# A change to a kernel

A Trainium2 kernel in Tile. Each change is traced through the code before it is run; then its result is given, and at the end why.

## The inputs

From the reference program:

~~~python
D_MODEL = 1024
BATCH = 1
SEQ = 1024
DEPTH = 2
DEC_BATCH = 8
DEC_SEQ = 4
PAST_LEN = 8192
PAGE_SIZE = 128
N_A_LAYERS = DEPTH // 2
N_B_LAYERS = DEPTH - N_A_LAYERS
GROUP_SIZE = 16
N_GROUPS = D_MODEL // GROUP_SIZE
STATE_N = 64
HEAD_DIM = 64
N_HEADS = D_MODEL // HEAD_DIM
N_KV_HEADS = 4
Q_PER_KV = N_HEADS // N_KV_HEADS
WINDOW = 128
D_FF = 4 * D_MODEL
EPS = 1e-6
DT_MIN = 1e-3
DT_MAX = 1e-1
F32 = jnp.float32
kernel_name = "yoco_s5_swa_sink_decoder_step"
_drawn_inputs = setup_inputs
def setup_inputs(seed: int = 0) -> dict:
    key = jax.random.key(seed)
    ks = jax.random.split(key, 32)
    def nrm(k, shape, scale):
        return jax.random.normal(k, shape, F32) * scale
    n_idx = jnp.arange(STATE_N, dtype=F32)
    a_shape = (N_A_LAYERS, N_GROUPS, STATE_N)
    return {
        "x_prompt": nrm(ks[0], (BATCH, SEQ, D_MODEL), 1.0),
        "x_sample": nrm(ks[1], (DEC_BATCH, DEC_SEQ, D_MODEL), 1.0),
        "state_ssm_re": nrm(ks[2], (N_A_LAYERS, DEC_BATCH, N_GROUPS, STATE_N), 0.5),
        "state_ssm_im": nrm(ks[3], (N_A_LAYERS, DEC_BATCH, N_GROUPS, STATE_N), 0.5),
        "cache_k": nrm(ks[4], (DEC_BATCH, WINDOW, N_KV_HEADS, HEAD_DIM), 1.0),
        "cache_v": nrm(ks[5], (DEC_BATCH, WINDOW, N_KV_HEADS, HEAD_DIM), 1.0),
        "norm_mix": 1.0 + nrm(ks[6], (DEPTH, D_MODEL), 0.02),
        "norm_ffn": 1.0 + nrm(ks[7], (DEPTH, D_MODEL), 0.02),
        "ssm_a_re": -0.5 + nrm(ks[8], a_shape, 0.01),
        "ssm_a_im": math.pi * n_idx + nrm(ks[9], a_shape, 0.01),
        "ssm_log_dt": jax.random.uniform(ks[10], (N_A_LAYERS, N_GROUPS), F32,
                                         minval=math.log(DT_MIN), maxval=math.log(DT_MAX)),
        "ssm_b_re": nrm(ks[11], (N_A_LAYERS, N_GROUPS, STATE_N, GROUP_SIZE), (2 * GROUP_SIZE) ** -0.5),
        "ssm_b_im": nrm(ks[12], (N_A_LAYERS, N_GROUPS, STATE_N, GROUP_SIZE), (2 * GROUP_SIZE) ** -0.5),
        "ssm_c_re": nrm(ks[13], (N_A_LAYERS, N_GROUPS, GROUP_SIZE, STATE_N), (2 * STATE_N) ** -0.5),
        "ssm_c_im": nrm(ks[14], (N_A_LAYERS, N_GROUPS, GROUP_SIZE, STATE_N), (2 * STATE_N) ** -0.5),
        "ssm_d": nrm(ks[15], (N_A_LAYERS, D_MODEL), 0.5),
        "ssm_w_glu": nrm(ks[16], (N_A_LAYERS, D_MODEL, 2 * D_MODEL), D_MODEL ** -0.5),
        "kv_norm": 1.0 + nrm(ks[17], (D_MODEL,), 0.02),
        "w_kv": nrm(ks[18], (D_MODEL, 2 * N_KV_HEADS * HEAD_DIM), D_MODEL ** -0.5),
        "k_norm": 1.0 + nrm(ks[19], (HEAD_DIM,), 0.02),
        "w_q": nrm(ks[20], (N_B_LAYERS, D_MODEL, N_HEADS * HEAD_DIM), D_MODEL ** -0.5),
        "q_norm": 1.0 + nrm(ks[21], (N_B_LAYERS, HEAD_DIM), 0.02),
        "attn_sinks": nrm(ks[22], (N_B_LAYERS, N_HEADS), 0.5),
        "w_o": nrm(ks[23], (N_B_LAYERS, N_HEADS * HEAD_DIM, D_MODEL), (N_HEADS * HEAD_DIM) ** -0.5),
        "w_up": nrm(ks[24], (DEPTH, D_MODEL, D_FF), D_MODEL ** -0.5),
        "w_down": nrm(ks[25], (DEPTH, D_FF, D_MODEL), D_FF ** -0.5),
    }
def setup_inputs(seed=0):
    import zlib
    import numpy as np
    out = dict(_drawn_inputs(seed))
    spreads = {}
    factors = {'ssm_a_re': 14.255, 'kv_norm': 2.865, 'k_norm': 2.827, 'q_norm': 8.0, 'attn_sinks': 8.0}
    for name, (base, spread) in spreads.items():
        noise = np.random.default_rng([zlib.crc32(name.encode()), seed]).standard_normal(out[name].shape)
        drawn = base * np.exp(spread * noise) if base else spread * noise
        out[name] = __import__('jax').numpy.asarray(drawn.astype(out[name].dtype))
    for name, factor in factors.items():
        out[name] = (out[name] * factor).astype(out[name].dtype)
    return out
~~~

## The kernel

This version passes the check below. Parts that the changes do not touch are left out, as marked.

~~~python
import math
from contextlib import ExitStack
import numpy as np
from concourse import mybir
import concourse.bass as bass
F=mybir.dt.float32; R=mybir.dt.float32r; I32=mybir.dt.int32
AF=mybir.ActivationFunctionType; OP=mybir.AluOpType
P=128; D=1024; NT=1056; NB=352; KT=8; DFF=4096; EPS=1e-6
G=64; LC=8; NCH=128
SLOT=2176
TOK=[128*j for j in range(8)]+[NT-P]
NEG=-1e30
SLOPES=[float(2.0**(-8.0*(h+1)/16)) for h in range(16)]
def host_consts():
    p=np.arange(128)
    c=np.zeros((128,128+16+128+2+4+8),np.float32)
    c[:,:128]=np.eye(128)
    c[:,128:144]=(p[:,None]%16==np.arange(16)[None])
    c[0,144:144+64]=1; c[1,144+64:144+128]=1
    c[:,272]=p<64; c[:,273]=p>=64
    hq=p%32
    for v in range(4): c[:,274+v]=np.where(hq<16,np.array(SLOPES,np.float32)[4*v+np.minimum(hq,15)//4],1.0)
# ... lines 23 to 26 left out
    nd=np.where((d>=0)&(d<128),-d,NEG).astype(np.float32)
    q=3-hq%4; ok=(hq<16)[:,None]
    d=q[:,None]+128-p[None]
    ns=np.zeros((128,192),np.float32)
    ns[:,:128]=np.where(ok,np.where((d>=0)&(d<128),-d,NEG),0)
    c2=np.arange(32); kq,kb=3-c2//8,c2%8
    for f in range(2):
        d=q[:,None]-kq[None]; same=kb[None]==(p//32+4*f)[:,None]
        ns[:,128+32*f:160+32*f]=np.where(ok,np.where(same&(d>=0),-d,NEG),0)
    sel=np.zeros((16,512),np.float32)
    for v in range(4):
# ... lines 38 to 40 left out
class Core:
    def __init__(self, ctx, tc, I, consts):
        self.tc=tc; self.nc=nc=tc.nc; self.ctx=ctx; self.I=I
        g=self.g=ctx.enter_context(tc.tile_pool(name="g",bufs=1))
        self.pools=ExitStack(); ctx.enter_context(self.pools)
        self.dp=ctx.enter_context(tc.tile_pool(name="dp",bufs=1,space=bass.MemoryType.DRAM))
        ctx.enter_context(tc.manual_schedule())
        self.x=[g.tile([P,NT],F,name=f"x{i}") for i in range(KT)]
        self.nsm=0
        self.small=g.tile([P,248],F,name="small")
        self.C=consts
        self.cst=g.tile([P,286],F,name="cst"); nc.sync.dma_start(self.cst,consts['cst'])
# ... lines 53 to 58 left out
        self.gcol=g.tile([P,48],F,name="gcol")
        self.ex=g.tile([P,1216],F,name="ex"); self.ex2=g.tile([P,848],F,name="ex2")
        self.accs=g.tile([P,2*NT],F,name="accs"); self.acc=self.accs[:,0:NT]; self.sqx=self.accs[:,NT:2*NT]
        self.new_rt()
        self.cs=g.tile([P,32],F,name="cs")
        nc.vector.memset(self.cs[:,0:1],1.0)
        nc.vector.memset(self.cs[:,1:2],math.pi/2)
        nc.vector.memset(self.cs[:,2:18],-0.5)
        self.ones=self.cs[:,0:1]; self.halfpi=self.cs[:,1:2]; self.mhalf=self.cs[:,2:18]
        self.ntq=0
        self.rtok=self.sm(9)
        self.wi=0; self.wfree=None
    def psum(self, **tags):
        self.pools.close()
        self.pp={t:self.pools.enter_context(self.tc.tile_pool(name="ps_"+t,bufs=n,space=bass.MemoryType.PSUM,reuse_waits="tile")) for t,n in tags.items()}
    auxtag="aux"
    def bank(self, tag=None):
        tag=tag or self.auxtag
        return self.pp[tag].tile([P,512],F,name="b_"+tag,tag="b_"+tag)
    def slot(self, i, dt=F, shape=(P,SLOT)):
        return self.g.tile(list(shape),dt,name=f"S{i}",tag=f"S{i}")
    def wt(self, i, dt=F, shape=(P,1024)):
        return self.g.tile(list(shape),dt,name=f"W{i}",tag=f"W{i}")
    def hl(self, i):
        return self.slot(i,R,(P,2,NT))
    def new_rt(self):
        self.rt=self.g.tile([P,2464],F,name="rt",tag="rt")
        self.rbc=self.rt[:,0:NT]; self.tqa=self.rt[:,NT:2464]
        self.tq=[self.tqa[:,i*NB:(i+1)*NB] for i in range(4)]
    def sm(self,n):
        a=self.small[:,self.nsm:self.nsm+n]; self.nsm+=n; assert self.nsm<=248; return a
    def load(self, i, ap, kt, m):
        t=self.wt(i,F,(P,kt,m))
        self.nc.sync.dma_start(t,ap)
        return t
    def split(self, i, raw, gam=None, eng=None):
        nc=self.nc; kt,m=raw.shape[1],raw.shape[2]
        hi=self.wt(3+i,R,(P,kt,m)); lo=self.wt(6+i,R,(P,kt,m))
        if gam is None:
            nc.scalar.copy(hi,raw)
            (eng or nc.vector).tensor_tensor(lo,raw,hi.bitcast(F),op=OP.subtract)
        else:
            for k in range(kt):
                nc.scalar.mul(hi[:,k,:],raw[:,k,:],gam[:,k:k+1])
            for k in range(kt):
                nc.vector.scalar_tensor_tensor(lo[:,k,:],raw[:,k,:],gam[:,k:k+1],hi[:,k,:].bitcast(F),op0=OP.mult,op1=OP.subtract)
        return hi,lo
    def prep(self, jobs):
        raws={}; ws={}; wid={}; lru=[0,1,2]
        at={}
        for i,j in enumerate(jobs):
            if j.get('w') is None: continue
            c=j.get('wid',lru[0]); lru.remove(c); lru.append(c); wid[i]=c
            at.setdefault(i-j.get('la',3),[]).append((0,i))
            at.setdefault(i-j.get('sa',2),[]).append((1,i))
        def loads(k):
            for o,i in at.get(k,[]):
                if o==0: raws[i]=self.load(wid[i],*jobs[i]['w'])
        def splits(k):
            for o,i in at.get(k,[]):
                if o==1: ws[i]=self.split(wid[i],raws.pop(i),jobs[i].get('gam'),jobs[i].get('eng'))
        for k in range(-3,0): loads(k)
        for k in range(-2,0): splits(k)
        return jobs,ws,loads,splits
    def run(self, st):
        jobs,ws,loads,splits=st
        prev=None
        for i,j in enumerate(jobs):
            loads(i)
            if 'pre' in j: j['pre']()
            if prev is not None: prev()
            splits(i)
            prev=j['mm'](ws.pop(i,None))
        if prev is not None: prev()
    def acc_tile(self):
        return [self.bank("acc") for _ in range(3)]
    late=()
    def mm_tile(self, ps, hi, lo, c0, X, start=True, stop=True, mid=None, kts=None):
        nc=self.nc; K=len(X)
        for k in (kts if kts is not None else range(K)):
            if self.late and k: self.late.pop(0)()
            if mid is not None: mid(k)
            x=X[k]
            for part,w in ((0,hi),(1,hi),(0,lo)):
                wk=w[:,k,c0:c0+P]
                for nb in range(3):
                    nc.tensor.matmul(ps[nb][:,:NB],wk,x[:,part,nb*NB:(nb+1)*NB],
                        start=start and k==0 and part==0 and w is hi, stop=stop and k==K-1 and w is lo)
    def nb(self,ap,i): return ap[:,i*NB:(i+1)*NB]
    def tmp(self):
        t=self.tq[self.ntq%4]; self.ntq+=1; return t
    def xsplit(self, x, i, gam=None):
        t=self.hl(i)
        for p in range(2): self.xpart(x,t,gam,p)
        return t
    def xpart(self, x, t, gam, p):
        nc=self.nc
        if gam is None:
            if p==0: nc.scalar.copy(t[:,0,:],x)
            else: nc.vector.tensor_tensor(t[:,1,:],x,t[:,0,:].bitcast(F),op=OP.subtract)
        else:
            if p==0: nc.scalar.mul(t[:,0,:],x,gam)
            else: nc.vector.scalar_tensor_tensor(t[:,1,:],x,gam,t[:,0,:].bitcast(F),op0=OP.mult,op1=OP.subtract)
    def xsq(self, x, first, tmp=None):
        nc=self.nc; tmp=self.sqx if tmp is None else tmp
        if first: nc.scalar.square(self.acc,x)
        else:
            nc.scalar.square(tmp,x)
            nc.vector.tensor_tensor(self.acc,self.acc,tmp,op=OP.add)
    def rms_tok(self):
        nc=self.nc
        ps=self.bank()
        for j in range(9):
            nc.tensor.matmul(ps[:,j:j+1],self.acc[:,TOK[j]:TOK[j]+P],self.ones,start=True,stop=True)
        r=self.rtok
        nc.vector.tensor_scalar(r,ps[:,:9],1.0/D,EPS,op0=OP.mult,op1=OP.add)
        nc.gpsimd.tensor_tensor(r,r,self.mhalf[:,:9],op=OP.pow)
        return r
    def bcast_tok(self, r, dst):
        nc=self.nc
        for j0,n in ((0,4),(4,4),(8,1)):
            ps=self.bank()
            for j in range(j0,j0+n):
                nc.tensor.transpose(ps[:,(j-j0)*P:(j-j0+1)*P],r[:,j:j+1].to_broadcast([P,P]),self.ident)
            if n>1: nc.scalar.copy(dst[:,j0*P:(j0+n)*P],ps)
            else: nc.scalar.copy(dst[:,1024:1056],ps[:,96:128])
    def mlp(self, w_up, w_down, X, H, final, first_mid=None):
        nc=self.nc; jobs=[]; kr=2 if first_mid else 1
        hs={}; first=[]
        free=list(H)
        def up(i):
            def mm(w):
                ps=self.acc_tile()
                def mid(k):
                    if i==0 and first_mid: first_mid(k)
                    if i==1 and k==kr: self.rms_tok()
                    if i==1 and k==kr+3: self.bcast_tok(self.rtok,self.rbc)
                self.mm_tile(ps,w[0],w[1],0,X,mid=mid)
                def evac():
                    c=free.pop(0); s=self.hl(c); hs[i]=(c,s)
                    for nb in range(3):
                        sl=slice(nb*NB,(nb+1)*NB)
                        t=self.tmp(); q=self.tmp()
                        nc.vector.scalar_tensor_tensor(t,ps[nb][:,:NB],0.0,self.rbc[:,sl],op0=OP.max,op1=OP.mult)
                        nc.scalar.square(s[:,0,sl],t)
                        nc.gpsimd.tensor_tensor(q,t,t,op=OP.mult)
                        nc.vector.tensor_tensor(s[:,1,sl],q,s[:,0,sl].bitcast(F),op=OP.subtract)
                if i==0:
                    first.append(evac); return None
                if i==1: first.pop()()
                return evac
            return dict(w=(w_up[:,i*P:(i+1)*P].rearrange("(k p) m -> p k m",p=P),8,P),mm=mm)
        def down(e,mp):
            def mm(w):
                Hs=[hs[4*e+k][1] for k in range(4)]
                pss=[self.acc_tile(),self.acc_tile()]
                def ev(j):
                    m=2*mp+j
                    for nb in range(3):
                        xn=self.nb(self.x[m],nb)
                        nc.vector.tensor_tensor(xn,xn,pss[j][nb][:,:NB],op=OP.add)
                    if e==7: final(m)
                if e==7 and mp==0:
                    for j in range(2): self.mm_tile(pss[j],w[0],w[1],j*P,Hs,kts=range(3))
                    for j in range(2): self.mm_tile(pss[j],w[0],w[1],j*P,Hs,kts=range(3,4))
                    ev(0)
                else:
                    self.mm_tile(pss[0],w[0],w[1],0,Hs)
                    ev(0)
                    self.mm_tile(pss[1],w[0],w[1],P,Hs)
                if mp==3:
                    for k in range(4): free.append(hs.pop(4*e+k)[0])
                return lambda: ev(1)
            return dict(w=(w_down[e*512:(e+1)*512,mp*256:(mp+1)*256].rearrange("(k p) m -> p k m",p=P),4,256),mm=mm)
        for e in range(8):
            for i in range(4*e+(1 if e else 0),min(4*e+5,32)): jobs.append(up(i))
            for mp in range(4): jobs.append(down(e,mp))
        return jobs
    def ssm(self, out_p, out_s, early):
        nc=self.nc; I=self.I; V=nc.vector; A=nc.scalar; PL=nc.gpsimd; T=nc.tensor
        self.psum(aux=8)
        S=self.Ss=[self.slot(i) for i in range(13)]; W=[self.wt(i) for i in range(9)]; X=self.x; ident=self.ident
        mult,add,sub=OP.mult,OP.add,OP.subtract
        x_t=[s[:,0:2048].rearrange("p (r d) -> p r d",r=2) for s in S[9:13]]
        def pc(t,a,n): return t[:,a:a+n]
        v3=lambda ap,g: ap.rearrange("p (g n) -> p g n",g=g)
        E_=[pc(S[i],0,1024).rearrange("p (c g k) -> p c g k",c=2,g=4) for i in (0,1)]
        U_=[v3(pc(S[i],1024,1152),8) for i in (0,1)]
        PT_=[v3(pc(S[i],0,1024),8) for i in (2,3)]
        Q_=[pc(S[i],1024,1152).rearrange("p (c g t e) -> p c g t e",c=2,g=4,t=9) for i in (2,3)]
        T_=[[W[0][:,0:848],W[6][:,0:848]],[S[i][:,0:848] for i in (4,5)]]
        H_=pc(S[4],1024,1096).rearrange("p (c g k) -> p c g k",c=2,g=4)
# ... lines 251 to 253 left out
        Z_=pc(S[7],0,1024).rearrange("p (c g k) -> p c g k",c=2,g=4)
        zs=v3(pc(S[7],1024,512),4)
        Kd=[pc(S[7],1536+240*i,240) for i in (0,1)]
        pt0=pc(S[8],0,512); pt1=pc(S[8],512,512)
        P_=pc(S[8],1024,1024).rearrange("p (c g t e) -> p c g t e",c=2,g=4,t=8)
# ... lines 259 to 286 left out
        def scatter(ft):
            for h in range(2):
                p0=32*(ft%4)+8*h
                dma(xst[ft//4][p0:p0+8,4-4*h:8-4*h,:],I['x_sample'][:,::-1,ft*128:ft*128+128])
# ... lines 291 to 313 left out
        def samples():
            A.activation(X[0][32:64,0:1024],xs,AF.Square,accum_out=ssq[32:64,8:9])
            V.tensor_scalar(ssq[32:64,8:9],ssq[32:64,8:9],1.0/D,EPS,op0=mult,op1=add)
            PL.tensor_tensor(ssq[32:64,8:9],ssq[32:64,8:9],self.mhalf[32:64,0:1],op=OP.pow)
            sxs=pc(W[3],808,8)[32:64]; V.tensor_scalar(sxs,self.stepx,ssq[32:64,8:9],None,op0=mult)
            pb=self.bank(); T.matmul(pb[:,0:8],self.selx,sxs,start=True,stop=True)
            V.tensor_copy(pc(W[3],800,8),pb[:,0:8])
# ... lines 321 to 327 left out
        are=pc(pr,0,32); aim=pc(pr,32,32); ldt=pc(pr,64,32); dt=pc(pr,96,32)
# ... lines 329 to 335 left out
        MAG=12582912.0
# ... lines 337 to 381 left out
        V.tensor_copy(rho8,mg[:,32:64])
        def cmul(eng,o,a,b,t):
            eng.tensor_tensor(o[0],a[0],b[0],op=mult)
            eng.tensor_tensor(t[0],a[1],b[1],op=mult)
            eng.tensor_tensor(o[1],a[0],b[1],op=mult)
            eng.tensor_tensor(t[1],a[1],b[0],op=mult)
            eng.tensor_tensor(o[0],o[0],t[0],op=sub)
            eng.tensor_tensor(o[1],o[1],t[1],op=add)
        def grow(eng,tab,lo,n,seed,tw):
            t=[tw[i][:,0:32*n].rearrange("p (g e) -> p g e",g=32) for i in range(2)]
            cmul(eng,[tab[:,c,:,lo:lo+n] for c in range(2)],[tab[:,c,:,lo-n:lo] for c in range(2)],
                 [s.unsqueeze(2).to_broadcast([P,32,n]) for s in seed],t)
# ... lines 394 to 402 left out
        for lo,j in ((2,2),(4,3),(8,4)): grow(PL,B16,lo,lo,sd(j),pt)
# ... lines 404 to 406 left out
        V.tensor_tensor(w2,nr,are,op=mult)
# ... lines 408 to 418 left out
        for lo,n,s in ((2,1,1),(3,2,2),(5,4,4)):
# ... lines 420 to 422 left out
        def xs_row(i):
            PL.tensor_tensor(xsb[i].rearrange("p g (r c) -> p r g c",r=8),xst[i].rearrange("p r (g c) -> p r g c",g=8),pc(W[3],800,8).unsqueeze(2).unsqueeze(3).to_broadcast([P,8,8,16]),op=mult)
        xs_row(0)
        for lo,j in ((2,6),(4,7)): grow(PL,A8,lo,lo,sd(j),pt)
# ... lines 427 to 435 left out
        def prelude2():
            pk=self.bank()
            V.memset(sk[0:1,544:672],1.0)
            T.matmul(pk[:,0:16],sk[0:1,544:672],sk[0:1,528:544],start=True,stop=True)
            for v in range(4):
                T.matmul(pk[:,16+v:17+v],sk[0:16,128*v:128*v+128],sk[0:16,512:513],start=True,stop=True)
            A.copy(self.sink,pk[:,0:16]); A.mul(self.nsink,pk[:,0:16],-1.0)
            A.copy(self.sinkS,pk[:,16:20]); A.mul(self.nsinkS,pk[:,16:20],-1.0)
            A.mul(self.gqk[:,0:1],self.gqk[:,0:1],0.125)
            V.tensor_tensor(Dg,self.gcol[:,0:8],self.gcol[:,8:16],op=mult)
            pb=self.bank()
            for c in range(2):
                for h in range(2):
                    T.transpose(pb[:,(2*c+h)*128:(2*c+h+1)*128],hn[:,c,h,:],ident)
            A.copy(pc(ac,1536,512),pb)
        kdd=self.dp.tile([8,16,1920],F,name="kdd")
        sh=[P,4,8,16]
        def gsl(ft): return slice(4*ft,4*ft+4)
        def s1_u(ft):
            for r in range(8):
                A.mul(uf[:,:,r,:],x_t[(7-r)//2][:,(7-r)%2,ft*128:ft*128+128].rearrange("p (g c) -> p g c",g=8),rp[:,7-r:8-r])
        def s1_p(ft,eng=PL,t=None):
            gs=gsl(ft); t=[a[:,0:512].rearrange("p (g t e) -> p g t e",g=4,t=8) for a in t or pt]
            cmul(eng,[P_[:,0],P_[:,1]],[ap9[:,c,gs,0:8].unsqueeze(3).to_broadcast(sh) for c in range(2)],
                 [Bg[:,c,gs,:].unsqueeze(2).to_broadcast(sh) for c in range(2)],t)
        def s1_e(ft,eng=PL,t=None):
            gs=gsl(ft); t=[a[:,0:512].rearrange("p (g t e) -> p g t e",g=4,t=8) for a in t or pt]
            E=E_[ft%2]
            cmul(eng,[E[:,c].rearrange("p g (t e) -> p g t e",e=16) for c in range(2)],[A8[:,c,gs,:].unsqueeze(3).to_broadcast(sh) for c in range(2)],
                 [B16[:,c,gs,:].unsqueeze(2).to_broadcast(sh) for c in range(2)],t)
        def s1_q(ft):
            gs=gsl(ft); sh9=[P,4,9,16]; Q=Q_[ft%2]
            t0=dt0.rearrange("p (g t e) -> p g t e",g=4,t=9); t1=dt1.rearrange("p (g t e) -> p g t e",g=4,t=9)
            a=[ap9[:,c,gs,:].unsqueeze(3).to_broadcast(sh9) for c in range(2)]
            q=[Cq[:,c,gs,:].unsqueeze(2).to_broadcast(sh9) for c in range(2)]
            V.tensor_tensor(Q[:,0],a[0],q[0],op=mult); V.tensor_tensor(t0,a[1],q[1],op=mult)
            V.tensor_tensor(Q[:,1],a[0],q[1],op=mult); V.tensor_tensor(t1,a[1],q[0],op=mult)
            V.tensor_tensor(Q[:,0],Q[:,0],t0,op=add)
            V.tensor_tensor(Q[:,1],Q[:,1],t1,op=sub)
        def s1_bd(ft):
            gs=gsl(ft); b=Bd[ft%2]
            for h in range(2):
                A.copy(b[64*h:64*h+64,:,:,16*h:16*h+16],Bg[64*h:64*h+64,:,gs,:])
        def s1_U(ft):
            U=U_[ft%2]
            for h in range(2):
                pb=self.bank()
                for i in range(4):
                    g=4*h+i
                    T.transpose(pb[:,i*128:i*128+128],uf[:,g,:,:],ident)
                A.copy(U[:,4*h:4*h+4,8:136],v3(pb,4))
            pb=self.bank(); p0=32*(ft%4)
            for g in range(8):
                T.transpose(pb[:,g*16:g*16+16],xsb[ft//4][p0:p0+16,g,:],ident[p0:p0+16,p0:p0+16])
            A.copy(U.rearrange("p g (a b) -> p g a b",b=8)[:,:,0:18:17,:],pb[:,0:128].rearrange("p (g a b) -> p g a b",g=8,a=2))
        kb={}
        def s1_K(ft):
            pb=kb[ft]=self.bank(); Q=Q_[ft%2]
            for gp in range(4):
                for c in range(2):
                    T.matmul(pb[32*gp:32*gp+32,0:128],Bd[ft%2][:,c,gp,:],Q[:,c,gp,0:8,:],start=c==0,stop=c==1)
        def s1_K2(ft):
            pb=kb.pop(ft); k=Kd[ft%2]
            V.scalar_tensor_tensor(k[:,112:128],self.mask16,Dg[:,ft:ft+1],pb[:,0:16],op0=mult,op1=add)
            V.tensor_copy(k[:,128:240],pb[:,16:128])
            kv=kdd[ft]
            dma(kv.rearrange("c (g x) -> g c x",x=240),k)
            for b in range(2):
                dma(T_[ft%2][b],bass.AP(kv.tensor,kv.offset+960*b,[[16,8],[1920,16],[1,848]]))
        def s1_PT(ft):
            PT=PT_[ft%2]
            for h in range(2):
                pb=self.bank()
                pv=pb.rearrange("p (a g c n) -> p a g c n",a=2,g=2,c=2)
                for a in range(2):
                    for c in range(2):
                        T.transpose(pv[:,a,:,c,:],P_[:,c,2*h+a,:,:],ident)
                A.copy(PT[:,4*h:4*h+4,:],v3(pb,4))
        def s2_S(ft):
            PT=PT_[ft%2]; U=U_[ft%2]
            bs=[self.bank() for _ in range(3)]
            for b,gg in ((0,(0,2,4)),(1,(1,3,5)),(2,(6,7))):
                for i,g in enumerate(gg):
                    T.matmul(bs[b][:,i*136:i*136+136],PT[:,g,:],U[:,g,8:144],start=True,stop=True)
            for c in range(2):
                for h in range(2):
                    A.copy(S2[64*h:64*h+64,c,0:3,:],v3(bs[h][64*c:64*c+64,0:408],3))
            for c in range(2):
                for h in range(2):
                    A.copy(S2[64*h:64*h+64,c,3,:],bs[2][64*c:64*c+64,136*h:136*h+136])
            A.copy(Shi[:,:,:,gsl(ft)].rearrange("p c b g -> p c g b"),S2[:,:,:,128:136])
        def s2_rot(ft,part):
            E=E_[ft%2]; Er,Ei=E[:,0],E[:,1]
            t0=dt0[:,0:512].rearrange("p (g k) -> p g k",g=4); t1=dt1[:,0:512].rearrange("p (g k) -> p g k",g=4)
            Sr,Si=S2[:,0,:,0:128],S2[:,1,:,0:128]
            if part:
                for c in range(2):
                    for gp in range(4):
                        V.tensor_tensor_scan(S2[:,c,gp,0:128],rho8[:,4*ft+gp:4*ft+gp+1].to_broadcast([P,128]),Z_[:,c,gp,:],0.0,mult,add)
                cmul(V,[H_[:,c,:,9:137] for c in range(2)],[Sr,Si],[Er,Ei],[t0,t1])
                return
            V.tensor_tensor(Z_[:,0],Sr,Er,op=mult); V.tensor_tensor(t0,Si,Ei,op=mult)
            V.tensor_tensor(Z_[:,1],Si,Er,op=mult); V.tensor_tensor(t1,Sr,Ei,op=mult)
            V.tensor_tensor(Z_[:,0],Z_[:,0],t0,op=add)
            V.tensor_tensor(Z_[:,1],Z_[:,1],t1,op=sub)
        def s2_h(ft):
            for c in range(2):
                A.copy(H_[:,c,:,0:8],h0[:,c,:,gsl(ft)].rearrange("p b g -> p g b"))
        def s3_y(ft,mid):
            A.copy(Hf[:,:,gsl(ft)],H_[:,:,:,136])
            Tt=T_[ft%2]; U=U_[ft%2]; Q=Q_[ft%2]
            for b in range(2):
                if b: mid()
                gg=[(4*b,4*b+2),(4*b+1,4*b+3)]; bs=[self.bank(),self.bank()]
                for i in range(2):
                    for h in range(2):
                        T.matmul(bs[h][:,i*136:i*136+136],Tt[b][:,(gg[h][i]-4*b)*240:(gg[h][i]-4*b)*240+128],U[:,gg[h][i],0:136],start=True,stop=False)
                    for c in range(2):
                        for h in range(2):
                            hs=slice(64*h,64*h+64)
                            T.matmul(bs[h][:,i*136:i*136+136],Q[hs,c,2*b+i,1:9,:],H_[hs,c,2*b+i,0:136],start=False,stop=c==1)
                for h in range(2):
                    A.activation(zy[:,4*b+h:4*b+h+3:2,:],v3(bs[h][:,0:272],2),AF.Gelu_apprx_tanh)
        def s3_zt(ft):
            for h in range(2):
                pb=self.bank()
                for i in range(4):
                    T.transpose(pb[:,i*128:i*128+128],zy[:,4*h+i,8:136],ident)
                A.copy(zt[:,:,64*h:64*h+64].rearrange("p t (g c) -> p g t c",g=4),pb.rearrange("p (g t c) -> p g t c",g=4,t=8))
            pb=self.bank()
            for g in range(8):
                T.transpose(pb[0:8,g*64:g*64+64],zy[0:64,g,0:8],ident[0:64,0:64])
            A.copy(zs[0:8].rearrange("p t (g c) -> p g t c",g=8),pb[0:8,:].rearrange("p (g t c) -> p g t c",g=8,t=4))
        def s3_zT(ft):
            for h in range(2):
                pb=self.bank()
                for i in range(4):
                    T.transpose(pb[:,i*128:i*128+128],zt[:,4*h+i,:],ident)
                A.copy(X[ft][:,0:1024].rearrange("p (k t) -> p t k",t=8)[:,4*h:4*h+4,:],v3(pb,4))
            pb=self.bank()
            for t in range(4):
                T.transpose(pb[:,(3-t)*8:(3-t)*8+8],zs[0:8,t,:],ident[0:8,0:8])
            A.copy(X[ft][:,1024:1056],pb[:,0:32])
        ok=lambda i: 0<=i<8
        zl=self.zs=[]
        def split_z(n):
            for k in range(len(zl),n): zl.append(self.xsplit(X[k],self.ZO[k]))
        s1_p(0,V,[dt0,dt1]); s1_u(0); s1_q(0); s1_PT(0); s1_U(0); s1_e(0,V,[dt0,dt1]); s1_p(1); xs_row(1)
        for i in range(-1,8):
            if ok(i+1): s2_S(i+1)
            if i==-1: s1_bd(0); prelude2()
            if ok(i+2): s1_u(i+2)
            K=lambda: s1_K(i+1) if ok(i+1) else None
            if ok(i): s3_y(i,K)
            else: K()
            if ok(i+1):
                s2_rot(i+1,0); s1_K2(i+1); s2_h(i+1); s2_rot(i+1,1)
            if ok(i+2): s1_bd(i+2); s1_q(i+2); s1_PT(i+2)
            if i==7: early()
            if ok(i): s3_zt(i)
            if ok(i+2): s1_U(i+2)
            if ok(i): s3_zT(i)
            if i==6: split_z(1)
            if i==7: split_z(3)
            if ok(i+2): s1_e(i+2)
            if ok(i+3): s1_p(i+3)
        split_z(8)
        sf=pc(S[7],0,512).rearrange("p (c b g) -> p c b g",c=2,b=8)
        t=[pc(S[7],512+256*i,256).rearrange("p (b g) -> p b g",b=8) for i in range(2)]
        a4=[ap9[:,c,:,4].unsqueeze(1).to_broadcast([P,8,32]) for c in range(2)]
        cmul(PL,[sf[:,0],sf[:,1]],a4,[h0[:,0],h0[:,1]],t)
        PL.tensor_tensor(sf,sf,Shi,op=add)
        ob=pc(S[7],1024,640)
        def states():
            pb=self.bank()
            for c in range(2):
                for h in range(2):
                    T.transpose(pb[:,(2*c+h)*128:(2*c+h)*128+128],sf[:,c,4*h:4*h+4,:],ident)
            A.copy(ob[:,0:512],pb)
            pb=self.bank()
            T.transpose(pb[0:64,0:128],Hf,ident)
            A.copy(ob[0:64,512:640],pb[0:64,0:128])
            for c in range(2):
                for h in range(2):
                    dma(out_s[c][0,4*h:4*h+4].rearrange("b (a g) n -> (b a) (g n)",g=2),ob[:,(2*c+h)*128:(2*c+h)*128+128])
                dma(out_p[c].rearrange("o b (a g) n -> (o b a) (g n)",g=2),ob[32*c:32*c+32,512:640])
        return states
    ZO=[8,0,2,1,3,5,4,6]
    def glu(self, w, final, tail, states):
        nc=self.nc; I=self.I
        xs=self.ex[0:32,0:1024]
        def pre():
            for q in range(4): nc.sync.dma_start(xs[8*q:8*q+8,:],I['x_sample'][:,3-q,:])
        def resid(m,h):
            x_t=[s[:,0:2048].rearrange("p (r d) -> p r d",r=2) for s in self.Ss[9:13]]
            c=slice(m*P,m*P+P)
            if h<2:
                pb=self.bank()
                for i in range(4):
                    r=4*h+i
                    nc.tensor.transpose(pb[:,i*P:i*P+P],x_t[r//2][:,r%2,c],self.ident)
                nc.scalar.copy(self.x[m][:,0:1024].rearrange("p (k t) -> p t k",t=8)[:,4*h:4*h+4,:],pb.rearrange("p (t k) -> p t k",t=4))
                return
            pb=self.bank()
            nc.tensor.transpose(pb[:,0:32],xs[:,c],self.ident[:32,:32])
            nc.scalar.copy(self.x[m][:,1024:1056],pb[:,0:32])
        def job(i):
            m=i//2; gate=i%2==0
            def mm(wt):
                ps=self.acc_tile()
                def mid(k):
                    if i==0 and k==1: states()
                    if i<4 and k>1: resid(2*i+(k-2)//3,(k-2)%3)
                self.mm_tile(ps,wt[0],wt[1],0,self.zs,mid=mid)
                def evac():
                    if gate:
                        for nb in range(3): nc.scalar.activation(self.nb(self.rbc,nb),ps[nb][:,:NB],AF.Sigmoid)
                    else:
                        if i==15: tail()
                        for nb in range(3):
                            t=self.tmp(); xn=self.nb(self.x[m],nb)
                            nc.vector.tensor_tensor(t,ps[nb][:,:NB],self.nb(self.rbc,nb),op=OP.mult)
                            nc.vector.tensor_tensor(xn,xn,t,op=OP.add)
                        final(m)
                return evac
            c0=(D if gate else 0)+m*P
            d=dict(w=(w[:,c0:c0+P].rearrange("(k p) m -> p k m",p=P),8,P),mm=mm)
            if i==0: d['pre']=pre
            return d
        return [job(i) for i in range(16)]
    def kvq(self, X, qs, vs, out):
        nc=self.nc; I=self.I; V=nc.vector; A=nc.scalar; T=nc.tensor; PL=nc.gpsimd
        gkv=self.gcol[:,24:32]; gq=self.gcol[:,32:40]
        self.kf=[self.acc,self.sqx]
        self.q=[None]*8; self.vw=self.ex2[:,0:256]
        self.scb=self.ex[:,64:1216].rearrange("p (j n) -> p j n",j=9)
        t18=self.sm(18); s18=self.sm(18)
        rb=self.rtok.unsqueeze(2).to_broadcast([P,9,2])
        pend=[]
        def norm(dst,g,sq):
            def ms():
                pb=self.bank()
                for j in range(9):
                    T.matmul(pb[:,2*j:2*j+2],sq[:,TOK[j]:TOK[j]+P],self.bones,start=True,stop=True)
                tv=t18.rearrange("p (j h) -> p j h",h=2); sv=s18.rearrange("p (j h) -> p j h",h=2)
                V.tensor_tensor(tv,pb[:,0:18].rearrange("p (j h) -> p j h",h=2),rb,op=OP.mult)
                V.tensor_tensor(tv,tv,rb,op=OP.mult)
                V.tensor_scalar(t18,t18,1.0/64,EPS,op0=OP.mult,op1=OP.add)
                PL.tensor_tensor(s18[:,0:9],t18[:,0:9],self.mhalf[:,0:9],op=OP.pow)
                PL.tensor_tensor(s18[:,9:18],t18[:,9:18],self.mhalf[:,0:9],op=OP.pow)
                PL.tensor_tensor(sv,sv,rb,op=OP.mult)
            def spread():
                A.copy(self.scb.rearrange("p j (h n) -> p (j h) n",h=2),s18.unsqueeze(2).to_broadcast([P,18,64]))
            def bc(i):
# ... lines 690 to 693 left out
                if n>1: d=dst()[:,j0*P:(j0+n)*P]; s=pb
                else: d=dst()[:,1024:1056]; s=pb[:,96:128]
                V.scalar_tensor_tensor(d,d,g,s,op0=OP.mult,op1=OP.mult)
            return [('ms',ms),('sp',spread)]+[('bc',lambda i=i: bc(i)) for i in range(3)]
        def due(k):
            t={-1:'bc',2:'bc',3:'ms',6:'sp'}.get(k)
            if pend and pend[0][0]==t: pend.pop(0)[1]()
        self.pend=pend
        def tile(dst,g,w,gam,first=False,last=False):
            def mm(wt):
                ps=self.acc_tile()
                def mid(k):
                    if first and k==7: self.rms_tok()
                    due(k)
                    if last and self.early and k: self.early.pop(0)()
                self.mm_tile(ps,wt[0],wt[1],0,X,mid=mid)
                def evac():
                    due(-1); due(-1)
                    for nb in range(3): A.copy(self.nb(dst(),nb),ps[nb][:,:NB])
                    t=self.sq7 if last else self.tqa[:,0:NT]
                    A.square(t,dst())
                    pend.extend(norm(dst,g,t))
                return evac
            return dict(w=(w.rearrange("(k p) m -> p k m",p=P),8,P),mm=mm,gam=gam)
        vps=[]
        def vjob(h):
            def mm(wt):
                vps.append(wt)
                if h==0: return None
                ob=[]
                self.v=self.slot(vs)[:,0:2048].rearrange("p (b d) -> p b d",b=8)
                def ev(j):
                    o=ob[j//2][:,(j%2)*256:(j%2)*256+256]
                    A.mul(self.v[:,j,:] if j<8 else self.vw,o,self.rtok[:,j:j+1])
                for j in range(9):
                    if j%2==0: ob.append(self.bank("acc"))
                    o=ob[-1][:,(j%2)*256:(j%2)*256+256]
                    for k in range(8):
                        x=X[k]; hi,lo=vps[k//4]
                        xh=x[:,0,TOK[j]:TOK[j]+P]; xl=x[:,1,TOK[j]:TOK[j]+P]
                        T.matmul(o,xh,hi[:,k%4,:],start=k==0,stop=False)
                        T.matmul(o,xh,lo[:,k%4,:],start=False,stop=False)
                        T.matmul(o,xl,hi[:,k%4,:],start=False,stop=k==7)
                    due(j)
                    if j%2==0 and j>1: ev(j-2); ev(j-1)
                def evac():
                    ev(8)
                    due(-1); due(-1)
                    nc.sync.dma_start(out['v_p'][0].rearrange("p h d -> p (h d)"),self.v[:,7,:])
                    for q in range(4):
                        nc.sync.dma_start(out['v_s'][:,124+3-q].rearrange("b h d -> b (h d)"),self.vw[96+8*q:104+8*q,:])
                return evac
            return dict(w=(I['w_kv'][512*h:512*h+512,256:512].rearrange("(k p) m -> p k m",p=P),4,256),mm=mm,gam=gkv[:,4*h:4*h+4])
        def q(m):
            if self.q[m] is None:
                t=self.slot(qs[m//2])
                self.q[m]=t[:,0:NT]; self.q[m+1]=t[:,NT:2*NT]
            return self.q[m]
        jobs=[tile(lambda t=t: self.kf[t],self.gqk[:,1:2],I['w_kv'][:,128*t:128*t+128],gkv,first=t==0) for t in range(2)]
        jobs+=[vjob(0),vjob(1)]
        nv=len(jobs)+1
        jobs+=[tile(lambda m=m: q(m),self.gqk[:,0:1],I['w_q'][0][:,128*m:128*m+128],gq,last=m==7) for m in range(8)]
        jobs[nv]['sa']=1
        return jobs
    def attn(self, X, out, final):
        nc=self.nc; I=self.I; V=nc.vector; A=nc.scalar; T=nc.tensor; PL=nc.gpsimd
        mult,add,sub=OP.mult,OP.add,OP.subtract
        ident=self.ident; dma=nc.sync.dma_start
        Z=lambda:None
        CH=((0,2),(2,4),(4,6),(6,8))
# ... lines 764 to 787 left out
        st=[[self.sm(4) for _ in range(4)] for _ in range(2)]
        sst=self.sm(8)
        def krow(v): return slice(64*(v%2),64*(v%2)+64)
        def build_k(v,p,eng=PL):
            kf=self.kf[v//2][:,0:1024]; a=krow(v); b=krow(v+p); k=Z.K[v%2]
            A.copy(k[b,0,:],kf[a])
            eng.tensor_tensor(k[b,1,:],kf[a],k[a,0,:].bitcast(F),op=sub)
        def build_q(v,hf,i,eng=PL):
            d=Z.Q[hf]; q=self.q[2*v+i][:,512*hf:512*hf+512]
            A.copy(d[0:64,2*i],q[0:64]); A.copy(d[64:128,2*i+1],q[64:128])
            eng.tensor_tensor(d[64:128,2*i],q[0:64],d[0:64,2*i].bitcast(F),op=sub)
            eng.tensor_tensor(d[0:64,2*i+1],q[64:128],d[64:128,2*i+1].bitcast(F),op=sub)
        def build_bias(v):
            for h in range(4): A.mul(Z.bias[:,h,:],Z.nd,SLOPES[4*v+h])
        live={}
# ... lines 803 to 815 left out
        def soft(s):
            S,k0,den,rd,nm=live[s]
            for h in range(4):
                A.activation(S[:,h,k0:257],S[:,h,k0:257],AF.Exp,bias=nm[:,h:h+1],accum_out=den[:,h:h+1])
        def norm(s):
            S,k0,den,rd,nm=live[s]
            for h in range(4):
                if h%2==0: V.reciprocal(rd[:,h:h+2],den[:,h:h+2])
                V.tensor_scalar(S[:,h,k0:256],S[:,h,k0:256],rd[:,h:h+1],None,op0=mult)
        def trans(s):
            S,k0,*_=live.pop(s)
            for kb in range(k0//128,2):
                pb=self.bank("pt")
                for h in range(4):
                    T.transpose(pb[:,128*h:128*h+128],S[:,h,128*kb:128*kb+128],ident)
                live[s,kb]=pb
        def copy_p(s):
            if s%8: A.copy(Z.PT[:,s%2,0,:],live.pop((s,0)))
            V.tensor_copy(Z.PT[:,s%2,1,:],live.pop((s,1)))
# ... lines 835 to 842 left out
        def split_o(s):
            v,b=divmod(s,8)
            if Z.oh is None: Z.oh=self.g.tile([P,2,2,2,288],R,name="oh",tag="rt")
# ... lines 846 to 867 left out
        def s_load(v):
            nc.sync.dma_start(Z.Kn,I['cache_k'][:,:,v,:].rearrange("b p d -> p b d"))
            nc.sync.dma_start(Z.Vc,I['cache_v'][:,:,v,:].rearrange("b p d -> p b d"))
# ... lines 871 to 896 left out
        def s_soft(v):
            nm,den,rd=live['s']; S=Z.Ss
            for f in range(2):
                A.activation(S[:,f,:],S[:,f,:],AF.Exp,bias=nm[:,f:f+1],accum_out=den[:,f:f+1])
        def s_norm(v):
            nm,den,rd=live['s']; S=Z.Ss
            V.reciprocal(rd,den)
            for f in range(2):
                V.tensor_scalar(S[:,f,0:160],S[:,f,0:160],rd[:,f:f+1],None,op0=mult)
        def s_trans(v):
            S=Z.Ss; pb=self.bank("acc")
# ... lines 908 to 921 left out
        def outk():
# ... lines 923 to 928 left out
            for q in range(4):
                nc.sync.dma_start(out['k_s'][:,124+3-q].rearrange("b h d -> b (h d)"),o[8*q:8*q+8,256:512])
        def early(i):
            if i==0: setup(); dma(Z.nd,self.C['nd']); w_load(0); build_k(0,0,V)
            if i==1: build_k(0,1,V)
            if i==2: build_q(0,0,0,V)
            if i==3: build_q(0,0,1,V)
            if i==4: build_bias(0)
            if i==6: scores(0,"acc"); soft(0)
        self.early=[lambda i=i: early(i) for i in range(7)]
# ... lines 939 to 949 left out
        def w_load(v):
            for h in range(2):
                raws[h]=self.load(h,I['w_o'][0][256*v:256*v+256,512*h:512*h+512].rearrange("(k p) m -> p k m",p=P),2,512)
        def outs(n,last=False):
            for i in range(min(n,len(todo))):
                v,c,m=todo.pop(0)
                pend.append((c,m,oproj(v,c,m),m%4==1 and not last))
        def adds():
            while pend: xadd(*pend.pop(0))
        def chunk(s):
            v,b=divmod(s,8)
            split_o(s)
            if b%2: todo.extend((v,b//2,m) for m in range(8))
        def step(s):
            v,b=divmod(s,8)
            adds()
            if s+1<32: scores(s+1)
            if b==1 and v: wts[v,0]=self.split(0,raws[0],eng=PL)
            if b%2: outs(1)
            trans(s)
            adds()
            copy_p(s)
            if s>28:
                for m in range(4): final(4*((s+1)%2)+m,256*((s-29)//2),256*((s-29)//2)+256,1)
            i=b if v else b-1
            if i==5: s_norm(v)
            if s+1<32: soft(s+1)
# ... lines 977 to 981 left out
            if s>27:
                for m in range(4): final(4*(s%2)+m,256*((s-28)//2),256*((s-28)//2)+256,0)
            if i==6:
                s_pv(v)
                if v<3: s_load(v+1)
            chunk(s)
            if b in (0,1): build_q(v,1,b)
            if b==2: wts[v,1]=self.split(1,raws[1],eng=PL)
            if v<3:
                if b in (2,3): build_k(v+1,b-2)
                if b in (4,5): build_q(v+1,0,b-4)
                if b==6: build_bias(v+1)
            if s>3 and self.pend: self.pend.pop(0)[1]()
            if s==1: outk(); dma(Z.ns,self.C['ns'])
            if s in (8,16):
# ... lines 997 to 1001 left out
            if i==5: s_trans(v)
            if b==4 and v<3: w_load(v+1)
            if s==31: adds()
        def ajob(i):
            def mm(w):
                if i==0:
                    self.psum(sc=2,pt=2,pv=1,acc=3); self.auxtag="acc"
                    start()
                for s in range(4*i,4*i+4): step(s)
                return None
            return dict(mm=mm)
        def tail(w):
            n=len(todo)-8
            for i in range(n): outs(1,True); adds()
            for m in range(4): final(4+m,256,512,1)
            for m in range(9):
                if m<8: outs(1,True); adds(); final(m,512,NT,0)
                if m: final(m-1,512,NT,1)
            self.auxtag="aux"; self.new_rt()
            return None
        return [ajob(i) for i in range(8)]+[dict(mm=tail)]
    def y_out(self, slots, y_p, y_s):
        nc=self.nc; self.late=[]; n=[0]; bufs=[]
        yp=y_p[0].rearrange("(b p) d -> p b d",p=P); ys=y_s.rearrange("b q d -> q b d")
        def part(m,i):
            c=slice(m*P,m*P+P)
            def go():
                if not bufs: bufs.extend(self.slot(k) for k in slots)
                pb=self.bank(); o=bufs[n[0]%len(bufs)]; n[0]+=1
                if i<2:
                    for j in range(4):
                        nc.tensor.transpose(pb[:,j*P:j*P+P],self.x[m][:,(4*i+j)*P:(4*i+j+1)*P],self.ident)
                    nc.scalar.copy(o[:,0:512],pb)
                    nc.sync.dma_start(yp[:,4*i:4*i+4,c],o[:,0:512].rearrange("p (b n) -> p b n",b=4))
                else:
                    nc.tensor.transpose(pb[0:32,0:P],self.x[m][:,1024:1056],self.ident)
                    nc.scalar.copy(o[0:32,0:P],pb[0:32,0:P])
                    for q in range(4): nc.sync.dma_start(ys[3-q][:,c],o[8*q:8*q+8,0:P])
            return go
        def final(m):
            self.late.extend(part(m,i) for i in range(3))
        return final
def yoco_kernel(tc, I, C, out):
    with ExitStack() as ctx:
        c=Core(ctx,tc,I,C)
        g=c.gcol; st=[]
        XS=[7,9,10,11,12,8,0,2]; H=[1,3,5,4,6]
        X=[None]*8
        def x0(m):
            c.xsq(c.x[m],m==0)
            if m<5 or m==7: X[m]=c.xsplit(c.x[m],XS[m],g[:,16+m:17+m])
        def tail():
            for m in (5,6): X[m]=c.xsplit(c.x[m],XS[m],g[:,16+m:17+m])
        jobs=c.glu(I['ssm_w_glu'][0],x0,tail,lambda: st[1]())
        X1=[None]*8
        def x1(m):
            X1[m]=c.xsplit(c.x[m],XS[m]); c.xsq(c.x[m],m==0)
        jobs+=c.mlp(I['w_up'][0],I['w_down'][0],X,H,x1)
        jobs+=c.kvq(X1,H[:4],H[4],out)
        XS2=H[:4]+[XS[i] for i in (0,1,2,5)]; H2=[H[4]]+[XS[i] for i in (3,4,6,7)]
        X2=[None]*8
        def x2(m,a,b,p):
            if X2[m] is None: X2[m]=c.hl(XS2[m])
            c.xpart(c.x[m][:,a:b],X2[m][:,:,a:b],g[:,40+m:41+m],p)
        jobs+=c.attn(XS,out,x2)
        def sq(m): c.xsq(c.x[m],m==0,c.rbc if m%2 else c.sqx)
        up=c.mlp(I['w_up'][1],I['w_down'][1],X2,H2,c.y_out(XS2[:4],out['y_p'],out['y_s']),sq)
        up[0].update(wid=2,la=2,sa=1,pre=lambda: c.psum(acc=6,aux=2),eng=c.nc.gpsimd); up[1].update(wid=0,sa=1); up[2].update(wid=1)
        st.append(None); states=c.ssm([out['re_p'],out['im_p']],[out['re_s'],out['im_s']],lambda: st.__setitem__(0,c.prep(jobs+up)))
        st.append(states)
        c.psum(acc=6,aux=2); c.new_rt()
        c.run(st[0])
        while c.late: c.late.pop(0)()
_INS=['x_prompt','x_sample','state_ssm_re','state_ssm_im','cache_k','cache_v','norm_mix','norm_ffn','ssm_a_re','ssm_a_im','ssm_log_dt',
      'ssm_b_re','ssm_b_im','ssm_c_re','ssm_c_im','ssm_d','ssm_w_glu','kv_norm','w_kv','k_norm','w_q','q_norm','attn_sinks','w_o','w_up','w_down']
_OUTS=[('y_p',(1,1024,1024)),('y_s',(8,4,1024)),('re_p',(1,1,64,64)),('im_p',(1,1,64,64)),('k_p',(1,128,4,64)),('v_p',(1,128,4,64)),
       ('re_s',(1,8,64,64)),('im_s',(1,8,64,64)),('k_s',(8,128,4,64)),('v_s',(8,128,4,64))]
def kernel(**inputs):
    import concourse.bacc as _bacc
    import concourse.tile as _tile
    from concourse.bass_utils import run_bass_kernel_spmd as _run
    nc=_bacc.Bacc("TRN2", target_bir_lowering=False, num_devices=1)
    arrays,I,C,out={},{},{},{}
    for name in _INS:
        a=np.ascontiguousarray(inputs[name])
        arrays[f"in_{name}_dram"]=a
        I[name]=nc.dram_tensor(f"in_{name}_dram",a.shape,mybir.dt.from_np(a.dtype),kind="ExternalInput").ap()
    for name,a in host_consts().items():
        arrays[f"const_{name}_dram"]=a
        C[name]=nc.dram_tensor(f"const_{name}_dram",a.shape,F,kind="ExternalInput").ap()
    for name,shape in _OUTS:
        out[name]=nc.dram_tensor(f"out_{name}_dram",shape,F,kind="ExternalOutput").ap()
# ... lines 1094 to 1098 left out
~~~

## The check

Each version is built for the chip and then run in the instruction-level simulator with its race detector on. The run must end, and the outputs must be finite and agree with the reference within bounds. A version can fail by a data race, a semaphore race, a deadlock, NaN or inf, wrong values, a read of memory that it has not written, or a refusal by the build. The simulator fills memory that was never written with NaN and refuses most reads of bytes that still belong to an earlier tile. Tile gives a tile its slot at its first write; tiles of one tag take their slots in the order in which the code first writes them, while other ready work may be reordered; a deadlock over slots is found when the kernel is built.

## Change 1, to the kernel above

~~~diff
--- before.py
+++ after.py
@@ -117,8 +117,6 @@
         def splits(k):
             for o,i in at.get(k,[]):
                 if o==1: ws[i]=self.split(wid[i],raws.pop(i),jobs[i].get('gam'),jobs[i].get('eng'))
-        for k in range(-3,0): loads(k)
-        for k in range(-2,0): splits(k)
         return jobs,ws,loads,splits
     def run(self, st):
         jobs,ws,loads,splits=st
@@ -127,14 +125,15 @@
             loads(i)
             if 'pre' in j: j['pre']()
             if prev is not None: prev()
+            if 'mid' in j: j['mid']()
             splits(i)
             prev=j['mm'](ws.pop(i,None))
         if prev is not None: prev()
     def acc_tile(self):
         return [self.bank("acc") for _ in range(3)]
     late=()
-    def mm_tile(self, ps, hi, lo, c0, X, start=True, stop=True, mid=None, kts=None):
-        nc=self.nc; K=len(X)
+    def mm_tile(self, ps, hi, lo, c0, X, start=True, stop=True, mid=None, kts=None, K=None):
+        nc=self.nc; K=K or len(X)
         for k in (kts if kts is not None else range(K)):
             if self.late and k: self.late.pop(0)()
             if mid is not None: mid(k)
@@ -147,15 +146,15 @@
     def nb(self,ap,i): return ap[:,i*NB:(i+1)*NB]
     def tmp(self):
         t=self.tq[self.ntq%4]; self.ntq+=1; return t
-    def xsplit(self, x, i, gam=None):
+    def xsplit(self, x, i, gam=None, eng=None):
         t=self.hl(i)
-        for p in range(2): self.xpart(x,t,gam,p)
+        for p in range(2): self.xpart(x,t,gam,p,eng)
         return t
-    def xpart(self, x, t, gam, p):
+    def xpart(self, x, t, gam, p, eng=None):
         nc=self.nc
         if gam is None:
             if p==0: nc.scalar.copy(t[:,0,:],x)
-            else: nc.vector.tensor_tensor(t[:,1,:],x,t[:,0,:].bitcast(F),op=OP.subtract)
+            else: (eng or nc.vector).tensor_tensor(t[:,1,:],x,t[:,0,:].bitcast(F),op=OP.subtract)
         else:
             if p==0: nc.scalar.mul(t[:,0,:],x,gam)
             else: nc.vector.scalar_tensor_tensor(t[:,1,:],x,gam,t[:,0,:].bitcast(F),op0=OP.mult,op1=OP.subtract)
@@ -578,28 +577,34 @@
             A.copy(X[ft][:,1024:1056],pb[:,0:32])
         ok=lambda i: 0<=i<8
         zl=self.zs=[]
-        def split_z(n):
-            for k in range(len(zl),n): zl.append(self.xsplit(X[k],self.ZO[k]))
+        def split_z(n,eng=None):
+            for k in range(len(zl),n): zl.append(self.xsplit(X[k],self.ZO[k],eng=eng))
         s1_p(0,V,[dt0,dt1]); s1_u(0); s1_q(0); s1_PT(0); s1_U(0); s1_e(0,V,[dt0,dt1]); s1_p(1); xs_row(1)
-        for i in range(-1,8):
+        for i in range(-1,7):
             if ok(i+1): s2_S(i+1)
             if i==-1: s1_bd(0); prelude2()
             if ok(i+2): s1_u(i+2)
             K=lambda: s1_K(i+1) if ok(i+1) else None
             if ok(i): s3_y(i,K)
             else: K()
-            if ok(i+1):
-                s2_rot(i+1,0); s1_K2(i+1); s2_h(i+1); s2_rot(i+1,1)
+            s2_rot(i+1,0); s1_K2(i+1); s2_h(i+1); s2_rot(i+1,1)
             if ok(i+2): s1_bd(i+2); s1_q(i+2); s1_PT(i+2)
-            if i==7: early()
+            if i==6: splits(-2)
             if ok(i): s3_zt(i)
             if ok(i+2): s1_U(i+2)
             if ok(i): s3_zT(i)
-            if i==6: split_z(1)
-            if i==7: split_z(3)
             if ok(i+2): s1_e(i+2)
             if ok(i+3): s1_p(i+3)
-        split_z(8)
+            if i==5: first,loads,splits=early(); loads(-3); split_z(1,PL)
+        self.psum(aux=5,acc=3); self.new_rt()
+        loads(-2); loads(-1)
+        split_z(3)
+        first(1)
+        s3_y(7,lambda: None)
+        first(3)
+        s3_zt(7)
+        split_z(7)
+        def rest(): s3_zT(7); split_z(8); splits(-1)
         sf=pc(S[7],0,512).rearrange("p (c b g) -> p c b g",c=2,b=8)
         t=[pc(S[7],512+256*i,256).rearrange("p (b g) -> p b g",b=8) for i in range(2)]
         a4=[ap9[:,c,:,4].unsqueeze(1).to_broadcast([P,8,32]) for c in range(2)]
@@ -619,10 +624,16 @@
                 for h in range(2):
                     dma(out_s[c][0,4*h:4*h+4].rearrange("b (a g) n -> (b a) (g n)",g=2),ob[:,(2*c+h)*128:(2*c+h)*128+128])
                 dma(out_p[c].rearrange("o b (a g) n -> (o b a) (g n)",g=2),ob[32*c:32*c+32,512:640])
-        return states
+        return rest,states
     ZO=[8,0,2,1,3,5,4,6]
-    def glu(self, w, final, tail, states):
+    def glu(self, w, final, tail, rest, states):
         nc=self.nc; I=self.I
+        def first(wt):
+            ps=self.g0=self.acc_tile(); done=[0]
+            def go(n):
+                self.mm_tile(ps,wt()[0],wt()[1],0,self.zs,kts=range(done[0],n),K=8); done[0]=n
+            return go
+        self.glu_first=first
         xs=self.ex[0:32,0:1024]
         def pre():
             for q in range(4): nc.sync.dma_start(xs[8*q:8*q+8,:],I['x_sample'][:,3-q,:])
@@ -642,11 +653,12 @@
         def job(i):
             m=i//2; gate=i%2==0
             def mm(wt):
-                ps=self.acc_tile()
+                ps=self.acc_tile() if i else self.g0
                 def mid(k):
-                    if i==0 and k==1: states()
-                    if i<4 and k>1: resid(2*i+(k-2)//3,(k-2)%3)
-                self.mm_tile(ps,wt[0],wt[1],0,self.zs,mid=mid)
+                    if i==0 and k==4: rest()
+                    if i==0 and k==6: states()
+                    if 0<i<5 and k>1: resid(2*(i-1)+(k-2)//3,(k-2)%3)
+                self.mm_tile(ps,wt[0],wt[1],0,self.zs,mid=mid,kts=None if i else range(3,8),K=8)
                 def evac():
                     if gate:
                         for nb in range(3): nc.scalar.activation(self.nb(self.rbc,nb),ps[nb][:,:NB],AF.Sigmoid)
@@ -660,7 +672,8 @@
                 return evac
             c0=(D if gate else 0)+m*P
             d=dict(w=(w[:,c0:c0+P].rearrange("(k p) m -> p k m",p=P),8,P),mm=mm)
-            if i==0: d['pre']=pre
+            if i==0: d.update(pre=pre,wid=1,eng=nc.gpsimd)
+            if i==1: d['mid']=lambda: self.psum(acc=6,aux=2)
             return d
         return [job(i) for i in range(16)]
     def kvq(self, X, qs, vs, out):
@@ -1052,7 +1065,7 @@
             if m<5 or m==7: X[m]=c.xsplit(c.x[m],XS[m],g[:,16+m:17+m])
         def tail():
             for m in (5,6): X[m]=c.xsplit(c.x[m],XS[m],g[:,16+m:17+m])
-        jobs=c.glu(I['ssm_w_glu'][0],x0,tail,lambda: st[1]())
+        jobs=c.glu(I['ssm_w_glu'][0],x0,tail,lambda: st[1][0](),lambda: st[1][1]())
         X1=[None]*8
         def x1(m):
             X1[m]=c.xsplit(c.x[m],XS[m]); c.xsq(c.x[m],m==0)
@@ -1067,9 +1080,15 @@
         def sq(m): c.xsq(c.x[m],m==0,c.rbc if m%2 else c.sqx)
         up=c.mlp(I['w_up'][1],I['w_down'][1],X2,H2,c.y_out(XS2[:4],out['y_p'],out['y_s']),sq)
         up[0].update(wid=2,la=2,sa=1,pre=lambda: c.psum(acc=6,aux=2),eng=c.nc.gpsimd); up[1].update(wid=0,sa=1); up[2].update(wid=1)
-        st.append(None); states=c.ssm([out['re_p'],out['im_p']],[out['re_s'],out['im_s']],lambda: st.__setitem__(0,c.prep(jobs+up)))
-        st.append(states)
-        c.psum(acc=6,aux=2); c.new_rt()
+        st.append(c.prep(jobs+up))
+        def early():
+            _,ws,loads,splits=st[0]
+            f=[]
+            def first(n):
+                if not f: f.append(c.glu_first(lambda: ws[0]))
+                f[0](n)
+            return first,loads,splits
+        st.append(c.ssm([out['re_p'],out['im_p']],[out['re_s'],out['im_s']],early))
         c.run(st[0])
         while c.late: c.late.pop(0)()
 _INS=['x_prompt','x_sample','state_ssm_re','state_ssm_im','cache_k','cache_v','norm_mix','norm_ffn','ssm_a_re','ssm_a_im','ssm_log_dt',
~~~

### Trace

**Step 1. The hunks.**
- `prep` drops the two warm-up loops. `run` gains a `mid` hook between `prev()` and `splits(i)`.
- `mm_tile` takes `K`. `xsplit`/`xpart` take `eng` for the subtract.
- `ssm`: the loop ends at i=6. `loads(-3)` and `split_z(1,PL)` run at the end of i=5, `splits(-2)` at i=6. Then come `psum(aux=5,acc=3)`, `new_rt`, `loads(-2)`, `loads(-1)`, `split_z(3)`, `first(1)`, `s3_y(7)`, `first(3)`, `s3_zt(7)` and `split_z(7)`. `rest` holds `s3_zT(7)`, `split_z(8)` and `splits(-1)`.
- `glu`: job 0 uses banks `g0`, k from 3 to 7, W index 1 and a GpSimd split. `resid` moves from jobs 0..3 to jobs 1..4. Job 1 reopens `acc=6,aux=2`.
- `yoco_kernel`: `prep` runs before `ssm`. `early` returns three callables.

**Step 2. Weight indices.** Does the forced `wid=1` upset the rotation? From `lru=[0,1,2]`, job 0 takes 1 (leaving [0,2,1]), job 1 takes 0, job 2 takes 2, job 3 takes 1. The period remains three. Loads fall at -3, -2, -1 for jobs 0, 1, 2, and splits at -2, -1, 0. Job 3 loads W1 at `loads(0)`, after `splits(-2)` consumed job 0's raw. Job 4 loads W0 at `loads(1)`, after `rest` split job 1. There are 16+64+12=92 weighted jobs before attention. Job 91 lands on 0 and job 90 on 1, then `up[0]` asks for 2, and 2 is the front of the list anyway. The V pair (jobs 82, 83) still keeps its slots, since job 85 splits at 84. The rotation is sound.

**Step 3. Are weights present before use?** `first` reads `lambda: ws[0]`, written by `splits(-2)` at i=6, before `first(1)`. `run` pops it only afterwards. `ws[1]` is filled in job 0 at k=4 and popped at i=1. Whether the setup's views in W1, W4 and W7 are dead when rewritten depends on left-out lines, so nothing is claimed there. The printed views of W0 and W6, `T_[0]`, are last read in `s3_y(6)`, ahead of `loads(-2)` and `splits(-1)`.

**Step 4. Early z splits.** ZO starts 8,0,2. S8 holds `pt0`, `pt1` and `P_`; their last uses are `s1_PT(7)` and `s1_e(7)`, both in i=5, before `split_z(1,PL)`. S0 and S2 hold the even-ft tables and end at `s3_y(6)`. S1, S3, S5 and S4 (k=3..6) end at `s3_y(7)`, ahead of `split_z(7)`. S6 is taken only in `rest` after `s3_zT(7)`. X[k] is complete for each k by its `s3_zT(k)`. The GpSimd subtract has only SBUF operands, which that engine may read.

**Step 5. Does splitting job 0's accumulation break it?** `first(1)` issues k=0 with start on its first matmul in each of three `g0` banks. `first(3)` adds k=1,2, job 0 adds k=3..7, and `K=8` puts stop at k=7. The Trainium skill's PSUM page says a start flag clears bits over its whole bank in the written quadrants, so intervening `s3_y` groups would matter only in the same bank. They use aux banks while `g0` holds three acc banks. The total is 5+3=8. `zs` has 3 entries at `first(3)`, 7 at job 0's start, and 8 after `rest` at k=4, before k=7 indexes it.

**Step 6. S7 and the pools.** `s3_zT(7)` reads `zs` at S7 columns 1024..1535, and `ob` begins at 1024. `rest` comes at k=4 and `states` at k=6 in code, so the write follows the read through the same tile. `sf` and its temporaries occupy 0..1023, over a `Z_` that is finished. Job 1's `mid` pool change follows `prev()`, which is job 0's evacuation, so `g0` is no longer needed. The new `rt` is first written by that evacuation.

**Step 7. Moved residuals, values.** `resid(2*(i-1)+(k-2)//3,(k-2)%3)` gives m=0,1 in job 1, 2,3 in job 2, 4,5 in job 3, and 6,7 in job 4. Each x[m] is restored before its add: m=0 is added after job 1, m=1 after job 3, m=6 after job 13. The values are right.

**Step 8. Moved residuals, source slots.** `resid` reads `x_t` from `self.Ss[9:13]`, the old tiles of S9..S12. Who next writes those tags? `XS=[7,9,10,11,12,8,0,2]` and `x0(m)` calls `c.xsplit(c.x[m],XS[m],...)`, so m=1 makes a new S9.
- First trip: job 1 (m=0) is evacuated in run iteration 2 and makes a new S7. That old tile was finished in `states`. Harmless.
- Middle trip: job 3 (m=1) returns an evacuation that `run` calls as `prev()` at i=4, before `j['mm']` of job 4. It ends in `final(1)`, whose `nc.scalar.mul(t[:,0,:],x,gam)` is the first write of the new S9.
- Then job 4 emits `resid(6,0)` at k=2 and `resid(7,0)` at k=5. With r=0 and r=1, both read `x_t[0]`, the old S9.

In the earlier code the last residuals were in job 3, ahead of that `prev()`. The change puts two readers of the old S9 behind the new tile's first write.

**Step 9. Consequence.** S9 has one slot (`g` has `bufs=1`). The old tile's release depends on all its accessors, including job 4's transposes. The new tile's first write, on ScalarE, waits for that release. Can those transposes finish first? Job 4's aux banks number two. `resid(6,0)`, `(6,1)`, `(6,2)` and `(7,0)` need four in sequence, so the later ones need ScalarE copies to empty banks. Those copies stand behind the waiting `scalar.mul` in code order, and the PSUM page states that ScalarE's queue is strict FIFO. The loop is: mul waits for the release of S9, the release waits for `resid(7,0)`'s transpose, that transpose waits for a bank, and the bank waits for a copy queued behind mul. The kernel enters `manual_schedule()`, so code order is the expected issue order. If the scheduler instead lifted the copies ahead of mul, no further dependency would close the loop, and the version could survive here.

**Step 10. Weighing.** The printed lines otherwise hold: rotation, accumulation, z slots and S7. The first fault met is S9 being claimed by `x0(1)` while job 4 still has to read it. It should surface as a slot deadlock at build. Reading another tile's data is the less likely form, because the release waits for its readers. The remaining doubt is reordering of the ScalarE copies.

Verdict before the run: it deadlocks (chance of passing: 17 in 100).

### Result

The version deadlocked.

~~~text
DeadlockException: Deadlock detected!
Tile W1_2656 (needed by I-2657, InstDMACopy from kernel.py::92) is waiting for a slot of tag 'W1' (without tag= or offset=, a tile's tag is its name) of pool 'g' (bufs=1); all of that tag's slots are held by W1_2336.
Tile S9_2460 (needed by I-2461, InstActivation from kernel.py::159) is waiting for a slot of tag 'S9' (without tag= or offset=, a tile's tag is its name) of pool 'g' (bufs=1); all of that tag's slots are held by S9_94.
Tile b_aux_2518 (needed by I-2519, InstMatmult from kernel.py::651) is waiting for a slot of tag 'b_aux' (without tag= or offset=, a tile's tag is its name) of pool 'ps_aux' (bufs=2); all of that tag's slots are held by b_aux_2488, b_aux_2503.
If the tiles on a line above must be live at the same time, raise bufs= for their tag or give some of them another tag.
  line 1113, in kernel: with _tile.TileContext(nc) as tc:
~~~

## Trying a fix

Steps 8 and 9 found this fault. S9_2460, first written by I-2461 (`kernel.py::159`, the `scalar.mul` in `final(1)`), waits for S9_94, the old `x_t[0]`. b_aux_2518 is job 4's third residual bank, behind b_aux_2488 and b_aux_2503. W1_2656 is job 9's load, waiting behind job 6's unsplit W1_2336.

~~~diff
--- before.py
+++ after.py
@@ -658,5 +658,5 @@
                     if i==0 and k==4: rest()
                     if i==0 and k==6: states()
-                    if 0<i<5 and k>1: resid(2*(i-1)+(k-2)//3,(k-2)%3)
+                    if 0<i<4: resid((8*(i-1)+k)//3,(8*(i-1)+k)%3)
                 self.mm_tile(ps,wt[0],wt[1],0,self.zs,mid=mid,kts=None if i else range(3,8),K=8)
                 def evac():
~~~

Jobs 1 to 3 have 24 k steps, exactly eight residuals of three parts, so the last reader of S9 is emitted before `final(1)`. Each x[m] is whole before its add: job 1 ends with m=0 and m=1 done. All z splits precede job 1. The new risk is a residual at k=0, just after the pool change; its bank waits only for earlier work. A race in left-out lines could still have been hidden by the deadlock. Chance of passing: 85 in 100.

The patched version passed the check.

The run confirms that ending the residuals in job 3 breaks the cycle; the patched version was not run on a chip. The patch cures the fault for the check. It gives up job 4's share and the free steps k=0 and k=1 of jobs 1 to 3, and keeps the early start of job 0. The race that the forecast thought possible in left-out lines did not appear.

## Why change 1 failed

The rule is in the code and the message: where `manual_schedule()` keeps each engine in code order, a tag with one slot (`bufs=1`) cannot pass to a new tile while the old tile's last reader is issued behind the new tile's first write and needs that write's engine to go on. Before the change, `i<4` ended the residuals in job 3, ahead of the `prev()` that runs `final(1)`.

On a chip. The build stops while the instructions are being ordered, so no program exists and nothing reaches a chip.

The trace in hindsight. Steps 8 and 9 decided it, and they hold: `final(1)` claims S9 before job 4 has emitted `resid(7,0)`, and two aux banks do not reach that far.

The doubt left in steps 9 and 10, that the ScalarE copies might be lifted ahead of the blocked `scalar.mul`, is settled by the stop: they were not. Step 3 named left-out lines for the W tiles. Step 4 rested partly on them for S6, whose views are not printed. The patched version passed with both parts unchanged. The trace did not foresee the stuck `W1` load, a consequence of the same stall.

To carry over. When a change moves reads of an old tile to a later job, find the write that first takes over the old tile's slot under that tag. Check for every moved read that it is issued before that write, or that nothing it needs is queued behind that write. Count also the PSUM banks those reads need, if the engine that empties them can be stopped at that same write.
